# A change to a kernel

A Trainium2 kernel in raw Bass. Each change is traced through the code before it is run; then its result is given, and at the end why.

## The inputs

From the reference program:

~~~python
D_MODEL = 1024
BATCH = 1
SEQ = 256
DEPTH = 2
GRID_W = 64
CTX_LEN = 256
HEADS_A = 4
HD_A = 64
VD_A = 2 * HD_A
WIDTH_A = HEADS_A * VD_A
HEADS_B = 4
KV_HEADS_B = 2
REP_B = HEADS_B // KV_HEADS_B
HD_B = 64
WIDTH_B = HEADS_B * HD_B
WINDOW = 128
BLOCK = 128
CONV_CH = 256
CONV_K = 31
MIX_WIDTH = WIDTH_A + WIDTH_B + CONV_CH
SEG_QA = HEADS_A * 2 * HD_A
SEG_KA = HEADS_A * 2 * HD_A
SEG_VA = HEADS_A * VD_A
SEG_QB = HEADS_B * HD_B
SEG_KB = KV_HEADS_B * HD_B
SEG_VB = KV_HEADS_B * HD_B
SEG_UC = 2 * CONV_CH
IN_WIDTH = SEG_QA + SEG_KA + SEG_VA + SEG_QB + SEG_KB + SEG_VB + SEG_UC
SPLIT_POINTS = (SEG_QA,
                SEG_QA + SEG_KA,
                SEG_QA + SEG_KA + SEG_VA,
                SEG_QA + SEG_KA + SEG_VA + SEG_QB,
                SEG_QA + SEG_KA + SEG_VA + SEG_QB + SEG_KB,
                SEG_QA + SEG_KA + SEG_VA + SEG_QB + SEG_KB + SEG_VB)
N_EXPERTS = 16
N_GROUPS = 4
EXPERTS_PER_GROUP = N_EXPERTS // N_GROUPS
TOP_K = 2
def setup_inputs(seed: int = 0) -> dict:
    key = jax.random.key(seed)
    ks = jax.random.split(key, 24)
    D = D_MODEL
    def nrm(k, shape, s):
        return jax.random.normal(k, shape, jnp.float32) * s
    return {
        'x': nrm(ks[0], (BATCH, SEQ, D), 1.0),
        'c': nrm(ks[1], (BATCH, D), 1.0),
        'ctx': nrm(ks[2], (BATCH, CTX_LEN, D), 1.0),
        'c_ctx': nrm(ks[3], (D,), 1.0),
        'w_ada': nrm(ks[4], (DEPTH, D, 6 * D), 0.5 * D ** -0.5),
        'b_ada': nrm(ks[5], (DEPTH, 6 * D), 0.02),
        'g_mix': 1.0 + nrm(ks[6], (DEPTH, D), 0.05),
        'w_in': nrm(ks[7], (DEPTH, D, IN_WIDTH), D ** -0.5),
        'diff_lambda': nrm(ks[8], (DEPTH, 4, HD_A), 0.1),
        'diff_norm_g': 1.0 + nrm(ks[9], (DEPTH, VD_A), 0.05),
        'attn_sink': nrm(ks[10], (DEPTH, HEADS_B), 0.5),
        'conv_w': nrm(ks[11], (DEPTH, CONV_K, CONV_CH), CONV_K ** -0.5),
        'conv_b': nrm(ks[12], (DEPTH, CONV_CH), 0.02),
        'conv_ln_g': 1.0 + nrm(ks[13], (DEPTH, CONV_CH), 0.05),
        'conv_ln_b': nrm(ks[14], (DEPTH, CONV_CH), 0.02),
        'w_out': nrm(ks[15], (DEPTH, MIX_WIDTH, D), MIX_WIDTH ** -0.5),
        'g_ffn': 1.0 + nrm(ks[16], (DEPTH, D), 0.05),
        'router_w': nrm(ks[17], (D, N_EXPERTS), D ** -0.5),
        'router_bias': nrm(ks[18], (N_EXPERTS,), 0.01),
        'w1': nrm(ks[19], (DEPTH, N_EXPERTS, D, EXPERT_FF), D ** -0.5),
        'w3': nrm(ks[20], (DEPTH, N_EXPERTS, D, EXPERT_FF), D ** -0.5),
        'w2': nrm(ks[21], (DEPTH, N_EXPERTS, EXPERT_FF, D), EXPERT_FF ** -0.5),
        'g_final': 1.0 + nrm(ks[22], (D,), 0.05),
    }
def setup_inputs(seed=0):
    import zlib
    import numpy as np
    out = dict(_drawn_inputs(seed))
    spreads = {}
    factors = {'diff_lambda': 2.881,
     'attn_sink': 25.563,
     'conv_b': 6.345,
     'conv_ln_g': 3.389,
     'conv_ln_b': 8.0,
     'diff_norm_g': 3.422}
    for name, (base, spread) in spreads.items():
        noise = np.random.default_rng([zlib.crc32(name.encode()), seed]).standard_normal(out[name].shape)
        drawn = base * np.exp(spread * noise) if base else spread * noise
        out[name] = jnp.asarray(drawn.astype(out[name].dtype))
    for name, factor in factors.items():
        out[name] = (out[name] * factor).astype(out[name].dtype)
    return out
~~~

## The kernel

This version passes the check below. Parts that the changes do not touch are left out, as marked.

~~~python
import math
from contextlib import ExitStack
import concourse.bass as bass
import numpy as np
from concourse import mybir
P = 128
D = 1024
KD = D // P
S_LAT = 256
S_CTX = 256
TOK = S_LAT + S_CTX
TILES = TOK // P
DEPTH = 2
GRID_W = 64
HD = 64
BLK_A, BLK_B = 4, 2
BLK = BLK_A + BLK_B
VW = 512 + 128
CH = 256
KCONV = 31
PADC = KCONV // 2
E_N, E_G, E_F = 16, 4, 512
SLOT = 64
JMAX = TOK // SLOT
EPS = 1e-6
BIG = 1e30
NO_ROW = 1 << 20
WINDOW = 128
CHUNK = 512
ADA_N = 6 * D // CHUNK
IN_N = 5
OUT_N = D // CHUNK
UNITS = ADA_N + IN_N + OUT_N + 3 * E_N
RING = 6
C_ID, C_TRI, C_ONE = 0, 128, 256
C_ROPE = 384
C_MASK = C_ROPE + 2 * 128
C_I16 = C_MASK + 2 * 256
C_I4 = C_I16 + 16
C_TOK = C_I4 + 4
C_W = C_TOK + TILES
def routed(l):
    return TOK if l < DEPTH - 1 else S_LAT
def lambda_init(l):
    return 0.8 - 0.6 * math.exp(-0.3 * l)
# ... lines 46 to 68 left out
    def put(key, banks=range(8), bank=None):
        if bank is None:
            name = tuple(banks)
            bank = name[turn.get(name, 0) % len(name)]
            turn[name] = turn.get(name, 0) + 1
        plan[key] = (bank, uses[bank])
        uses[bank] += 1
# ... lines 76 to 118 left out
def in_jobs(l):
    q_tiles = TILES if l == 0 else 2
    return ([("uc", f) for f in (2, 3, 0, 1)] + [("ka", t) for t in range(TILES)] + [("b", t) for t in range(TILES)]
            + [("va", t) for t in range(TILES)] + [("qa", t) for t in range(q_tiles)])
def units_of(l):
    return [(i, u) for i in range(TILES if l == 0 else 2) for u in range(BLK)]
def t_jobs(l):
    return [(n, m) for n, (_, u) in enumerate(units_of(l)) for m in range(1 if u < BLK_A else 2)]
# ... lines 127 to 139 left out
def hybrid_moe_kernel(nc, A):
    fp32, i32 = mybir.dt.float32, mybir.dt.int32
    ALU, ACT, AX = mybir.AluOpType, mybir.ActivationFunctionType, mybir.AxisListType
    PLAN, USES = bank_plan()
    ctx = ExitStack()
    with ctx:
        def sb(name, shape, dt=fp32):
            return ctx.enter_context(nc.sbuf_tensor(name, shape, dt))
        def sem(name):
            return ctx.enter_context(nc.semaphore(name))
        def sems(name, n):
            return [sem(f"{name}_{k}") for k in range(n)]
        ring = sb("ring", [P, RING, KD, CHUNK])
        X = sb("X", [P, TILES, D])
        HT = sb("HT", [P, KD, TOK])
        gate = sb("gate", [P, 2, D])
        cst = sb("cst", [P, C_W])
        SC = sb("SC", [P, KD, 32])
        PC = sb("PC", [P, DEPTH, 15])
        NC = sb("NC", [P, DEPTH, 5])
        CW = sb("CW", [P, 2, DEPTH * KCONV])
# ... lines 161 to 165 left out
        AB = sb("AB", [P, 2, 2, KD])
        MCOL = sb("MCOL", [P, 2, 2, KD])
        half = sb("half", [P, 1])
# ... lines 169 to 180 left out
        AW = 2560 + 2 * 3072 + 1024 + 1144 + 1024 + 3840
        area = sb("area", [P, AW])
        at = [0]
        def cut(width, start=None):
            if start is not None:
                at[0] = start
            piece = area[:, at[0]:at[0] + width]
            at[0] += width
            assert at[0] <= AW, at[0]
            return piece
        V = cut(TILES * VW, 0).rearrange("p (t w) -> p t w", t=TILES)
        qT = cut(BLK * TOK).rearrange("p (b t) -> p b t", b=BLK)
        kT = cut(BLK * TOK).rearrange("p (b t) -> p b t", b=BLK)
        G = cut(2 * TOK).rearrange("p (c t) -> p c t", c=2)
        ZP_AT = at[0]
# ... lines 196 to 198 left out
        PB = cut(2048, S1).rearrange("p (b m k) -> p b m k", b=2, m=2)
        aT = cut(1024).rearrange("p (b k) -> p b k", b=2)
        O = [cut(BLK * P), area[:, ZP_AT:ZP_AT + BLK * P]]
        RT = cut(1024, S1).rearrange("p (b k) -> p b k", b=2)
        ST = cut(1024).rearrange("p (b k) -> p b k", b=2)
        bias12 = cut(1024).rearrange("p (b k) -> p b k", b=2)
        mst = cut(512)
        YS = cut(TILES * D, 0).rearrange("p (t d) -> p t d", t=TILES)
        bias0 = cut(512)
        mst0 = cut(512)
        PR = cut(128)
        CR = cut(128)
        CRS = cut(128)
        CWR = cut(256)
        DL = cut(DEPTH * 4 * HD).rearrange("p (l a d) -> p l a d", l=DEPTH, a=4)
        DLP = cut(DEPTH * 2 * HD).rearrange("p (l a d) -> p l a d", l=DEPTH, a=2)
        MR = cut(128)
        SI = cut(512).bitcast(i32)
        BC = cut(2 * 2 * D, 0).rearrange("p (c v d) -> p c v d", c=2, v=2)
        GF = cut(D)
# ... lines 219 to 221 left out
        R_AT = at[0]
        RW = 64
        def rt_tile(width):
            return cut(width)
        e_s, e_b, e_v, e_t, e_eq = (rt_tile(RW).rearrange("p (t e) -> p t e", e=E_N) for _ in range(5))
        oh = [rt_tile(RW).rearrange("p (t e) -> p t e", e=E_N) for _ in range(2)]
        MM = rt_tile(RW).rearrange("p (t e) -> p t e", e=E_N)
# ... lines 229 to 236 left out
        ROWI = rt_tile(2 * TILES).bitcast(i32).rearrange("p (k t) -> p k t", k=2)
# ... lines 238 to 242 left out
        TBi = TBf.bitcast(i32)
        DR = cut(4).bitcast(i32)
        gidx = cut(1).bitcast(i32)
        sidx = cut(1).bitcast(i32)
        xg = cut(D)
        YM_AT = at[0]
        xT = cut(KD * SLOT, 0).rearrange("p (k s) -> p k s", k=KD)
# ... lines 250 to 253 left out
        Y = cut(2 * TILES * D // 2, 0).rearrange("p (k b d) -> p k b d", k=2, b=2)
        GFIN = cut(D, 4096)
        ps = ctx.enter_context(nc.psum_tensor("ps", [P, 8, CHUNK], fp32))
        B_XT, B_GT, B_W13, B_W2 = 0, 1, 2, 3
        modD = nc.dram_tensor("mod_rows", [DEPTH, 2, 6 * D], fp32).ap()
        h2D = [nc.dram_tensor(f"h2_rows_{l}", [routed(l), D], fp32).ap() for l in range(DEPTH)]
        yD = [nc.dram_tensor(f"expert_rows_{l}", [2 * routed(l), D], fp32).ap() for l in range(DEPTH)]
        slotD = [nc.dram_tensor(f"slot_rows_{l}", [SLOT * E_N * JMAX, 4], i32).ap() for l in range(DEPTH)]
# ... lines 262 to 267 left out
        x_in = sem("x_in")
# ... lines 269 to 287 left out
        ln_v = sems("ln_variance", DEPTH)
        ln_r = sems("ln_rstd", DEPTH)
# ... lines 290 to 311 left out
        gath = sems("tokens_gathered", DEPTH)
        xt_full = sems("xT_product", DEPTH)
        xt_rdy = sems("xT_copied", DEPTH)
        gt_full = sems("gT_product", DEPTH)
        gt_rdy = sems("gT_copied", DEPTH)
        w13_full = sems("w13_product", DEPTH)
        si_rdy = sems("silu_made", DEPTH)
        g_rdy = sems("hidden_made", DEPTH)
        w2_full = sems("w2_product", DEPTH)
        y_rdy = sems("y_copied", DEPTH)
        scat = sems("y_scattered", DEPTH)
        y_in = sems("y_in", DEPTH)
        comb = sems("y_added", DEPTH)
        pe_passed = sem("pe_waits_passed")
        pool_passed = sem("pool_waits_passed")
        fin_ss = sem("final_squares")
        fin_rs = sem("final_rstd")
        fin_g = sem("final_gain_in")
        fin_o = sem("final_made")
        stored = sem("output_stored")
        def bank(key):
            return ps[:, PLAN[key][0], :]
        def claim(pe, key):
            b, u = PLAN[key]
            if u:
                pe.wait_ge(evict[b], u)
        def made(ins, key):
            ins.then_inc(full[PLAN[key][0]], 1)
        def wait_made(e, key):
            b, u = PLAN[key]
            e.wait_ge(full[b], u + 1)
        def taken(ins, key):
            ins.then_inc(evict[PLAN[key][0]], 1)
        def wait_taken(e, key):
            b, u = PLAN[key]
            e.wait_ge(evict[b], u + 1)
        def barrier(e, n):
            e.drain().then_inc(phase, 1)
            e.wait_ge(phase, 4 * n)
        def hold(e, semaphore, value, passed):
            e.wait_ge(semaphore, value)
            e.sem_inc(passed, 1)
        def bar(l, k):
            return 6 * l + k
# ... lines 356 to 358 left out
        U_ADA = [0, 1, 2, 3] + [4 + IN_N + k for k in range(8)]
        U_IN = {"uc": 4, "ka": 5, "b": 6, "va": 7, "qa": 8}
        IN_COL = {"qa": 0, "ka": 1, "va": 2, "b": 3, "uc": 4}
        U_OUT = 4 + IN_N + 8
        U_MOE = U_OUT + OUT_N
        def slot(l, n):
            return (UNITS * l + n) % RING
        def use(l, n):
            return (UNITS * l + n) // RING
        def arrived(e, l, n):
            e.wait_ge(ring_full[slot(l, n)], 16 * (use(l, n) + 1))
# ... lines 370 to 373 left out
        w2_v = A["w2"].rearrange("l e (k p) n -> l e p k n", p=P)
        block = ctx.enter_context(nc.Block())
        @block.sync
        def _(sp):
            def load(l, n, src):
                if use(l, n):
                    sp.wait_ge(ring_free[slot(l, n)], use(l, n))
                sp.dma_start(ring[:, slot(l, n)], src).then_inc(ring_full[slot(l, n)], 16)
            for l in range(DEPTH):
                order = sorted([(U_ADA[j], w_ada_v[l, :, :, j * CHUNK:(j + 1) * CHUNK]) for j in range(ADA_N)]
                               + [(U_IN[s], w_in_v[l, :, :, IN_COL[s] * CHUNK:(IN_COL[s] + 1) * CHUNK]) for s in U_IN]
                               + [(U_OUT + h, w_out_v[l, :, :, h * CHUNK:(h + 1) * CHUNK]) for h in range(OUT_N)],
                               key=lambda x: x[0])
                for n, src in order:
                    load(l, n, src)
                with sp.Fori(0, E_N // 2) as i:
                    for q in range(2):
                        e = 2 * i + q
                        for w in range(3):
                            n = U_MOE + 3 * q + w
                            sp.wait_ge(ring_free[slot(l, n)], i + use(l, n))
                            dst = ring[:, slot(l, n)]
                            if w < 2:
                                src = w13_v[w][l, bass.ds(e, 1)].squeeze(0)
                            else:
                                src = w2_v[l, bass.ds(e, 1)].squeeze(0)
                                dst = dst.rearrange("p k n -> p (k n)").rearrange("p (k n) -> p k n", k=4)
                            sp.dma_start(dst, src).then_inc(ring_full[slot(l, n)], 16)
        @block.gpsimd
        def _(pool):
            g = nc.gpsimd
            g.memset(half[:], -0.5)
            g.memset(SC[:], 0.0)
            sv = SI.rearrange("p (r w) -> p r w", w=4)
            g.memset(sv, 0)
            pool.drain()
            g.memset(sv[:, :, 1:2], NO_ROW)
            pool.drain().then_inc(setup, 1)
            pool.wait_ge(setup, 1)
            for l in range(DEPTH):
                pool.dma_start(slotD[l].rearrange("(p r) w -> p (r w)", p=SLOT), SI[0:SLOT, :]).then_inc(si_out, 16)
            def rsqrt(out, s_, m_, n):
                g.tensor_scalar(m_, s_, 1.0 / n, EPS, ALU.mult, ALU.add)
                pool.drain()
                return g.tensor_tensor(out, m_, half[:].to_broadcast(list(out.shape)), ALU.pow)
            for l in range(DEPTH):
                nq = TILES if l == 0 else 2
                conds = 2 if l == 0 else 1
                def load_bias(dst, q):
                    for j in range(4):
                        col = (4 * q + j) * CHUNK
                        pool.dma_start(dst[32 * j:32 * j + 32, :],
                                       A["b_ada"][l:l + 1, col:col + CHUNK].broadcast_to([32, CHUNK])).then_inc(bias_in[l], 16)
                def store_mod(src, q):
                    pool.wait_ge(mod_sb[l], q + 1)
                    for j in range(4):
                        col = (4 * q + j) * CHUNK
                        pool.dma_start(modD[l, :, col:col + CHUNK], src[32 * j:32 * j + 2, :]).then_inc(mod_out[l][q], 16)
                load_bias(bias0, 0)
                pool.wait_ge(ss_done[l], 1)
# ... lines 434 to 441 left out
                barrier(pool, bar(l, 1))
                g.memset(zpad[:, :, :, 0:PADC], 0.0)
                g.memset(zpad[:, :, :, PADC + S_LAT:], 0.0).then_inc(pads[l], 1)
                load_bias(bias12[:, 0], 1)
                load_bias(bias12[:, 1], 2)
                store_mod(mst, 1)
                pool.wait_ge(ln_v[l], 1)
                n_ln = TOK if l == 0 else S_LAT
                g.tensor_tensor(G[:, 1, 0:n_ln], G[:, 0, 0:n_ln], half[:].to_broadcast([P, n_ln]), ALU.pow).then_inc(ln_r[l], 1)
                store_mod(mst, 2)
                for q in (1, 2):
                    pool.wait_ge(mod_out[l][q], 64)
                barrier(pool, bar(l, 2))
                for cnd in range(conds):
                    pool.dma_start(gate[:, cnd], modD[l, cnd:cnd + 1, 2 * D:3 * D].broadcast_to([P, D])).then_inc(gate_in[l], 16)
# ... lines 457 to 468 left out
                for k in range(2):
                    for i in range(nq):
                        pool.indirect_dma_start(slotD[l], bass.IndirectOffsetOnAxis(ap=ROWI[:, k, i:i + 1], axis=0),
                                                PLi[:, k, i, :], None).then_inc(slot_out[l], 16)
                pool.wait_ge(slot_out[l], 16 * 2 * nq)
                pool.dma_start(TBi[0:SLOT, :], slotD[l].rearrange("(p r) w -> p (r w)", p=SLOT)).then_inc(tb_in[l], 16)
                barrier(pool, bar(l, 4))
                for cnd in range(conds):
                    pool.dma_start(gate[:, cnd], modD[l, cnd:cnd + 1, 5 * D:6 * D].broadcast_to([P, D])).then_inc(gate_in[l], 16)
                g.memset(DR[0:SLOT, :], NO_ROW)
                g.memset(ym[0:SLOT, :], 0.0)
                pool.drain().then_inc(init_m[l], 1)
                pool.wait_ge(tb_in[l], 16)
                pool.wait_ge(h2_out[l], 16 * nq)
                done = pool.alloc_register(f"pool_blocks_{l}")
                pool.reg_mov(done, 0)
                def scatter(b):
                    g.tensor_copy(sidx[0:SLOT, :], DR[0:SLOT, bass.ds((b + 2) % 4, 1)])
                    pool.drain()
                    pool.indirect_dma_start(yD[l], bass.IndirectOffsetOnAxis(ap=sidx[0:SLOT, :], axis=0), ym[0:SLOT, :], None,
                                            bounds_check=2 * routed(l) - 1, oob_is_err=False).then_inc(scat[l], 16)
                def step(col):
                    b = pool.snap(done)
                    hold(pool, xt_full[l], b + 1, pool_passed)
                    pool.reg_add(done, done, 1)
                    g.tensor_copy(gidx[0:SLOT, :], TBi[0:SLOT, bass.ds(4 * col, 1)])
                    g.tensor_copy(DR[0:SLOT, bass.ds(b % 4, 1)], TBi[0:SLOT, bass.ds(4 * col + 1, 1)])
                    pool.drain()
                    pool.indirect_dma_start(xg[0:SLOT, :], None, h2D[l], bass.IndirectOffsetOnAxis(ap=gidx[0:SLOT, :], axis=0)).then_inc(gath[l], 16)
                    hold(pool, y_rdy[l], b + 1, pool_passed)
                    scatter(b)
                with pool.Fori(0, E_N) as e:
                    blocks = pool.value_load(nb[0:1, bass.ds(e, 1)], min_val=0, max_val=JMAX)
                    step(e * JMAX)
                    with pool.If(blocks > 1):
                        with pool.Fori(1, blocks) as j:
                            step(e * JMAX + j)
                b = pool.snap(done)
                hold(pool, y_rdy[l], b + 1, pool_passed)
                scatter(b)
                hold(pool, y_rdy[l], b + 2, pool_passed)
                scatter(b + 1)
                hold(pool, scat[l], 16 * b + 32, pool_passed)
                barrier(pool, bar(l, 5))
                y_v = yD[l].rearrange("(k t p) d -> p k t d", k=2, p=P)
# ... lines 514 to 525 left out
        def _(act):
# ... lines 527 to 529 left out
            def par(dst, src):
                act.dma_start(dst, src).then_inc(par_in, 16)
# ... lines 532 to 537 left out
            par(CWR[0:DEPTH * KCONV, :], A["conv_w"].rearrange("l k c -> (l k) c"))
            par(DL.rearrange("p l a d -> p (l a d)"),
                A["diff_lambda"].rearrange("l a d -> (l a d)").rearrange("(o n) -> o n", o=1).broadcast_to([P, DEPTH * 4 * HD]))
            par(rw[:], A["router_w"].rearrange("(k p) e -> p k e", p=P))
            par(rb[:], A["router_bias"].rearrange("(o n) -> o n", o=1).broadcast_to([P, E_N]))
            par(sink[:].rearrange("p l h -> p (l h)"), A["attn_sink"].rearrange("l h -> (l h)").rearrange("(o n) -> o n", o=1).broadcast_to([P, DEPTH * 4]))
            act.dma_start(X[:, 0:2], A["x"].rearrange("b (t p) d -> p (b t) d", p=P)).then_inc(x_in, 16)
            act.dma_start(X[:, 2:4], A["ctx"].rearrange("b (t p) d -> p (b t) d", p=P)).then_inc(x_in, 16)
            act.wait_ge(par_in, 16 * N_PAR)
            s.activation(CRS[0:16, :], CR[0:16, :], ACT.Silu).then_inc(c_silu, 1)
            act.wait_ge(lam_sum, 1)
            s.activation(lamx[:], lamx[:], ACT.Exp).then_inc(lam_exp, 1)
            for l in range(DEPTH):
                nq = TILES if l == 0 else 2
                n_ln = TOK if l == 0 else S_LAT
                if l == 0:
                    act.wait_ge(x_in, 32)
                for t in range(TILES):
                    last = s.activation(YS[:, t], X[:, t], ACT.Square, accum_out=ss[:, t:t + 1])
# ... lines 557 to 568 left out
                def st_free(job):
                    k = staged.index(job)
                    if k >= 2:
                        wait_made(act, ("inT", l) + staged[k - 2])
                def copy_T(job):
                    seg, t = job
                    key = ("inT", l) + job
                    wait_made(act, key)
                    src = bank(key).rearrange("p (b t) -> p b t", b=4)
                    cols = slice(t * P, (t + 1) * P)
                    if seg == "b":
                        if t < 2 or l == 0:
                            s.activation(qT[:, 4:6, cols], src[:, 0:2], ACT.Identity)
                        last = s.activation(kT[:, 4:6, cols], src[:, 2:4], ACT.Identity)
                    else:
                        last = s.activation((qT if seg == "qa" else kT)[:, 0:4, cols], src, ACT.Identity)
                    taken(last, key)
                prev = None
                for job in in_jobs(l):
# ... lines 588 to 598 left out
                    elif seg in ("ka", "qa") and t >= 2:
                        wait_made(act, key)
                        st_free(job)
                        taken(s.activation(stg, bank(key), ACT.Identity), key)
                    elif seg == "b" and t >= 2:
                        wait_made(act, key)
                        st_free(job)
                        if l == 0:
                            s.activation(stg[:, 0:256], bank(key)[:, 0:256], ACT.Identity)
                        for a in range(2):
                            s.activation(stg[:, 256 + a * 64:].rearrange("p (j d) -> p j d", d=64)[:, 0::2],
                                         bank(key)[:, 256:384].rearrange("p (j d) -> p j d", d=64), ACT.Identity)
                        taken(s.activation(V[:, t, 512:640], bank(key)[:, 384:512], ACT.Identity), key)
                    if prev:
                        copy_T(prev)
                    prev = job if job in staged else None
                if prev:
                    copy_T(prev)
                act.wait_ge(ln_d[l], 1)
                s.activation(G[:, :, 0:n_ln], acc[:, :, 0:n_ln], ACT.Square).then_inc(ln_sq[l], 1)
                act.wait_ge(ln_n[l], 1)
                for c2 in range(2):
                    last = s.activation(G[:, c2, 0:n_ln], acc[:, c2, 0:n_ln], ACT.Exp, bias=NC[:, l, 2 + c2:3 + c2], scale=NC[:, l, c2:c2 + 1])
                last.then_inc(ln_e[l], 1)
                barrier(act, bar(l, 2))
                units, tj = units_of(l), t_jobs(l)
                def exps(n):
                    i, u = units[n]
                    kw = TOK if i < 2 else S_CTX
                    b = n % 2
                    act.wait_ge(nm_done[l], n + 1)
# ... lines 630 to 644 left out
                def copy_aT(k):
                    n, m = tj[k]
                    kw = TOK if units[n][0] < 2 else S_CTX
                    key = ("T", l, k)
                    wait_made(act, key)
                    if k >= 2:
                        wait_made(act, ("O", l, k - 2))
                    taken(s.activation(aT[:, k % 2, 0:kw], bank(key)[:, 0:kw], ACT.Identity), key)
                def mixed(i):
                    cols = slice(i * P, (i + 1) * P)
                    wait_made(act, ("MA", l, i))
                    taken(s.activation(HT[:, 0:4, cols], bank(("MA", l, i)).rearrange("p (b t) -> p b t", b=4), ACT.Identity,
                                       scale=NC[:, l, 4:5]), ("MA", l, i))
                    wait_made(act, ("MB", l, i))
                    taken(s.activation(HT[:, 4:6, cols], bank(("MB", l, i))[:, 0:256].rearrange("p (b t) -> p b t", b=2), ACT.Identity), ("MB", l, i))
# ... lines 660 to 667 left out
                def second(i):
                    act.wait_ge(x_add[l], i + 1)
                    s.activation(H2[:, i], X[:, i], ACT.Square, accum_out=ss[:, i:i + 1]).then_inc(ss2[l], 1)
                def route(i):
                    act.wait_ge(h2_done[l], i + 1)
                    act.dma_start(h2D[l].rearrange("(t p) d -> t p d", p=P)[i], H2[:, i]).then_inc(h2_out[l], 16)
                    for h in range(2):
                        key = ("h2T", l, i, h)
                        wait_made(act, key)
                        if i:
                            wait_made(act, ("rt", l, i - 1))
                        taken(s.activation(hTr[:, 4 * h:4 * h + 4], bank(key).rearrange("p (b t) -> p b t", b=4), ACT.Identity), key)
                    key = ("rt", l, i)
                    wait_made(act, key)
                    taken(s.activation(e_t[:, i], bank(key)[:, 0:E_N], ACT.Exp, scale=-1.0), key)
# ... lines 683 to 688 left out
                barrier(act, bar(l, 4))
                act.wait_ge(nb_ready[l], 1)
                done = act.alloc_register(f"act_blocks_{l}")
                act.reg_mov(done, 0)
                def step():
                    b = act.snap(done)
                    act.wait_ge(xt_full[l], b + 2)
                    s.activation(xT.rearrange("p k s -> p (k s)"), ps[:, B_XT, :], ACT.Identity).then_inc(xt_rdy[l], 1)
                    act.wait_ge(w13_full[l], b + 1)
                    s.activation(sg[0:SLOT, :], ps[0:SLOT, B_W13, :], ACT.Silu).then_inc(si_rdy[l], 1)
                    act.reg_add(done, done, 1)
                with act.Fori(0, E_N) as e:
                    blocks = act.value_load(nb[0:1, bass.ds(e, 1)], min_val=0, max_val=JMAX)
                    step()
                    with act.If(blocks > 1):
# ... lines 704 to 717 left out
        def _(dve):
# ... lines 719 to 740 left out
            for l in range(DEPTH):
# ... lines 742 to 745 left out
                def mod_rows(q, bias, dst):
                    key = ("ada", l, q)
                    wait_made(dve, key)
                    dve.wait_ge(bias_in[l], 64 * (1 if q == 0 else 3))
                    if q == 2:
                        dve.wait_ge(mod_out[l][1], 64)
                    taken(v.tensor_tensor(dst, bank(key), bias, ALU.add), key)
                    dve.drain().then_inc(mod_sb[l], 1)
# ... lines 754 to 789 left out
                def conv(n):
                    for _ in range(n):
                        next(taps, None)
# ... lines 793 to 847 left out
                for c2 in range(2):
                    last = v.scalar_tensor_tensor(acc[:, c2, 0:n_ln], bank(key)[:, 0:n_ln], -1.0 / CH, acc[:, c2, 0:n_ln], ALU.mult, ALU.add)
                taken(last, key)
                dve.drain().then_inc(ln_d[l], 1)
                mod_rows(1, bias12[:, 0], mst)
                key = ("var", l)
                wait_made(dve, key)
                taken(v.tensor_scalar(G[:, 0, 0:n_ln], bank(key)[:, 0:n_ln], 1.0 / CH, EPS, ALU.mult, ALU.add), key)
                dve.drain().then_inc(ln_v[l], 1)
                dve.wait_ge(ln_r[l], 1)
                for c2 in range(2):
                    last = v.tensor_tensor(acc[:, c2, 0:n_ln], acc[:, c2, 0:n_ln], G[:, 1, 0:n_ln], ALU.mult)
                last.then_inc(ln_n[l], 1)
                mod_rows(2, bias12[:, 1], mst)
                dve.wait_ge(ln_e[l], 1)
                v.tensor_scalar(G[:, :, 0:n_ln], G[:, :, 0:n_ln], 1.0, None, ALU.add)
                for c2 in range(2):
                    v.tensor_scalar(acc[:, c2, 0:n_ln], acc[:, c2, 0:n_ln], PC[:, l, 11 + c2:12 + c2], PC[:, l, 13 + c2:14 + c2], ALU.mult, ALU.add)
                dve.drain()
                v.reciprocal(G[:, :, 0:n_ln], G[:, :, 0:n_ln])
                dve.drain()
                wait_made(dve, ("in", l) + in_jobs(l)[-1])
                v.tensor_tensor(HT[:, 6:8, 0:n_ln], acc[:, :, 0:n_ln], G[:, :, 0:n_ln], ALU.mult)
                barrier(dve, bar(l, 2))
                units, tj = units_of(l), t_jobs(l)
# ... lines 873 to 899 left out
                def probs(n):
# ... lines 901 to 910 left out
                    else:
                        dve.wait_ge(ex_done[l], sum(1 for _, x_ in units[:n + 1] if x_ >= BLK_A))
                        v.tensor_tensor(sums[:, b], sums[:, b], es[:, b], ALU.add)
                        dve.drain()
                        v.reciprocal(rec[:, n % 4], sums[:, b]).then_inc(pr_done[l], 1)
                def take_o(k):
                    n, m = tj[k]
# ... lines 918 to 929 left out
                def head_norm(i):
                    dve.wait_ge(o_rs[l], i + 1)
                    oa = O[i % 2][:, 0:512].rearrange("p (h d) -> p h d", h=4)
                    v.tensor_tensor(oa, oa, rs4[:, i % 2].unsqueeze(2).to_broadcast([P, 4, P]), ALU.mult).then_inc(o_done[l], 1)
                for st_ in attention_steps(l):
                    if st_[0] == "S":
# ... lines 936 to 947 left out
                def add_out(i):
                    cnd = i // 2
                    if i == 0:
                        dve.wait_ge(gate_in[l], 16 * conds)
                    for h in range(OUT_N):
                        key = ("wo", l, i, h)
                        wait_made(dve, key)
                        taken(v.tensor_tensor(tmp[:, h], bank(key), gate[:, cnd, h * CHUNK:(h + 1) * CHUNK], ALU.mult), key)
                    dve.drain()
                    v.tensor_tensor(X[:, i], X[:, i], tmp.rearrange("p b k -> p (b k)"), ALU.add)
                    dve.drain().then_inc(x_add[l], 1)
                def make_h2(i):
                    cnd = i // 2
                    dve.wait_ge(rs2[l], i + 1)
                    v.scalar_tensor_tensor(H2[:, i], X[:, i], rstd[:, i:i + 1], BC[:, cnd, 1], ALU.mult, ALU.mult)
                    dve.drain()
                    v.tensor_tensor(H2[:, i], H2[:, i], BC[:, cnd, 0], ALU.add).then_inc(h2_done[l], 1)
# ... lines 965 to 973 left out
                def T3(x_, n=E_N):
                    return x_[:, 0:nq]
                def over(x_, n):
                    return x_[:, 0:nq].unsqueeze(2).to_broadcast([P, nq, n])
                def consts(c0, n):
                    return cst[:, c0:c0 + n].unsqueeze(1).to_broadcast([P, nq, n])
# ... lines 980 to 1001 left out
                def first_max(val, n, c_iota, mxv, eq, cand, low, out):
                    v.tensor_reduce(mxv[:, 0:nq], T3(val), AX.X, ALU.max)
                    dve.drain()
                    v.tensor_tensor(T3(eq), T3(val), over(mxv, n), ALU.is_ge)
                    dve.drain()
                    v.scalar_tensor_tensor(T3(cand), T3(eq), -float(n), consts(c_iota, n), ALU.mult, ALU.add)
                    dve.drain()
                    v.tensor_reduce(low[:, 0:nq], T3(cand), AX.X, ALU.min)
                    dve.drain()
                    v.tensor_tensor(T3(out), T3(cand), over(low, n), ALU.is_equal)
                    dve.drain()
# ... lines 1013 to 1049 left out
                dve.drain()
                v.tensor_scalar(nbi[0:1, :], nbi[0:1, :], float(SLOT - 1), None, ALU.add)
                v.tensor_scalar(ji[:, :, 0:nq], rki[:, :, 0:nq], 6, None, ALU.arith_shift_right)
                v.tensor_scalar(pi[:, :, 0:nq], rki[:, :, 0:nq], SLOT - 1, None, ALU.bitwise_and)
                dve.drain()
                v.tensor_scalar(nb[0:1, :], nbi[0:1, :], 6, None, ALU.arith_shift_right)
# ... lines 1056 to 1060 left out
                v.tensor_scalar(ROWI[:, :, 0:nq], rowf[:, :, 0:nq], float(E_N * JMAX), None, ALU.add)
                dve.drain().then_inc(pl_done[l], 1)
                barrier(dve, bar(l, 4))
                dve.drain().then_inc(nb_ready[l], 1)
                dve.wait_ge(init_m[l], 1)
                dve.wait_ge(tb_in[l], 16)
                dve.sem_inc(y_rdy[l], 2)
                done = dve.alloc_register(f"dve_blocks_{l}")
                dve.reg_mov(done, 0)
                def copy_gT(b):
                    dve.wait_ge(gt_full[l], b)
                    v.tensor_copy(gT.rearrange("p k s -> p (k s)"), ps[:, B_GT, 0:4 * SLOT]).then_inc(gt_rdy[l], 1)
                def copy_y(b):
                    dve.wait_ge(w2_full[l], b)
                    dve.wait_ge(scat[l], 16 * b + 16)
                    v.tensor_copy(ym[0:SLOT, 0:CHUNK], ps[0:SLOT, B_W2, :])
                    v.tensor_copy(ym[0:SLOT, CHUNK:D], ps[SLOT:P, B_W2, :]).then_inc(y_rdy[l], 1)
                def step(col, first=False):
                    b = dve.snap(done)
                    if not first:
                        copy_gT(b)
                    dve.wait_ge(si_rdy[l], b + 1)
                    v.scalar_tensor_tensor(gg[0:SLOT, :], sg[0:SLOT, :], TBf[0:SLOT, bass.ds(4 * col + 2, 1)], ps[SLOT:P, B_W13, :],
                                           ALU.mult, ALU.mult).then_inc(g_rdy[l], 1)
                    if not first:
                        copy_y(b)
                    dve.reg_add(done, done, 1)
                def expert(e, first=False):
                    blocks = dve.value_load(nb[0:1, bass.ds(e, 1)], min_val=0, max_val=JMAX)
                    step(e * JMAX, first)
                    with dve.If(blocks > 1):
                        with dve.Fori(1, blocks) as j:
                            step(e * JMAX + j)
# ... lines 1094 to 1116 left out
        def _(pe):
            t_ = nc.tensor
            def mm(out, lhsT, rhs, first, last_):
                return t_.matmul(out, lhsT, rhs, start=first, stop=last_)
            pe.wait_ge(cst_in, 16)
# ... lines 1122 to 1130 left out
            def ada(l, q):
                key = ("ada", l, q)
                claim(pe, key)
                for j in range(4):
                    arrived(pe, l, U_ADA[4 * q + j])
                for k in range(KD):
                    for j in range(4):
                        last = mm(bank(key)[32 * j:32 * j + 32, :], SC[:, k], ring[:, slot(l, U_ADA[4 * q + j]), k], k == 0, k == KD - 1)
                made(last, key)
                for j in range(4):
                    pe.drain().then_inc(ring_free[slot(l, U_ADA[4 * q + j])], 1)
            for l in range(DEPTH):
# ... lines 1143 to 1159 left out
                def transposes(job):
                    key = ("inT", l) + job
                    wait_taken(pe, ("in", l) + job)
                    claim(pe, key)
                    stg = ST[:, staged.index(job) % 2]
                    for b in range(2 if job[0] == "b" and job[1] >= 2 and l else 0, 4):
                        last = t_.transpose(bank(key)[:, b * P:(b + 1) * P], stg[:, b * P:(b + 1) * P], ident)
                    made(last, key)
# ... lines 1168 to 1290 left out
                def gT_product(b, free=()):
                    hold(pe, g_rdy[l], b, pe_passed)
                    for k in range(4):
                        last = t_.transpose(ps[:, B_GT, k * SLOT:(k + 1) * SLOT], gg[0:SLOT, k * P:(k + 1) * P], ident[0:SLOT, 0:SLOT])
                        if k < len(free):
                            last.then_inc(ring_free[free[k]], 1)
                    last.then_inc(gt_full[l], 1)
                def w2_product(b, sl, until=None):
                    pe.wait_ge(gt_rdy[l], b)
                    pe.wait_ge(y_rdy[l], b + 1)
                    if until is not None:
                        pe.wait_ge(ring_full[sl], until)
                    w = ring[:, sl].rearrange("p k n -> p (k n)").rearrange("p (k n) -> p k n", k=4)
                    for k in range(4):
                        for h in range(2):
                            last = mm(ps[64 * h:64 * h + 64, B_W2, :], gT[:, k], w[:, k, h * CHUNK:(h + 1) * CHUNK], k == 0, k == 3)
                    last.then_inc(w2_full[l], 1)
                def step(slots, prev_slot, waits, free=(), first=False):
                    b = pe.snap(done)
                    hold(pe, gath[l], 16 * b + 16, pe_passed)
                    for k in range(KD):
                        last = t_.transpose(ps[:, B_XT, k * SLOT:(k + 1) * SLOT], xg[0:SLOT, k * P:(k + 1) * P], ident[0:SLOT, 0:SLOT])
                        if k < len(free):
                            last.then_inc(ring_free[free[k]], 1)
                    last.then_inc(xt_full[l], 1)
                    if not first:
                        gT_product(b)
                    pe.wait_ge(xt_rdy[l], b + 1)
                    if waits:
                        for q in range(2):
                            pe.wait_ge(ring_full[slots[q]], waits[q])
                    for k in range(KD):
                        for h in range(2):
                            last = mm(ps[64 * h:64 * h + 64, B_W13, :], xT[:, k], ring[:, slots[h], k], k == 0, k == KD - 1)
                    last.then_inc(w13_full[l], 1)
                    if not first:
                        w2_product(b, prev_slot, waits[2] if waits else None)
                    pe.reg_add(done, done, 1)
                def expert(i, q, first=False):
                    e = 2 * i + q
                    n = [U_MOE + 3 * q + w for w in range(3)]
                    sl = [slot(l, x_) for x_ in n]
                    waits = [16 * (use(l, x_) + i) + 16 for x_ in n[:2]]
                    before = n[0] - 1
                    waits.append(16 * (use(l, before) + i) + 16)
                    free = []
                    if not first:
                        free = [slot(l, n[0] - 3), slot(l, n[0] - 2)]
                        if not (isinstance(i, int) and e < 2):
                            free.append(slot(l, n[0] - 4))
                    blocks = pe.value_load(nb[0:1, bass.ds(e, 1)], min_val=0, max_val=JMAX)
                    step(sl, slot(l, before), waits, free, first)
                    with pe.If(blocks > 1):
                        hold(pe, ring_full[sl[2]], 16 * (use(l, n[2]) + i) + 16, pe_passed)
                        with pe.Fori(1, blocks):
                            step(sl, sl[2], None)
# ... lines 1347 to 1358 left out
N_PAR = 2 + 5 * DEPTH + 5
_NAMES = ["x", "c", "ctx", "c_ctx", "w_ada", "b_ada", "g_mix", "w_in", "diff_lambda", "diff_norm_g", "attn_sink", "conv_w", "conv_b",
          "conv_ln_g", "conv_ln_b", "w_out", "g_ffn", "router_w", "router_bias", "w1", "w3", "w2", "g_final"]
def kernel(**inputs):
# ... lines 1363 to 1365 left out
    arrays, A = {}, {}
    for name in _NAMES:
        a = np.ascontiguousarray(inputs[name])
        arrays[f"in_{name}"] = a
        A[name] = nc.dram_tensor(f"in_{name}", a.shape, mybir.dt.from_np(a.dtype), kind="ExternalInput").ap()
    arrays["in_cst"] = constants()
    A["cst"] = nc.dram_tensor("in_cst", arrays["in_cst"].shape, mybir.dt.float32, kind="ExternalInput").ap()
    A["out"] = nc.dram_tensor("out", (1, S_LAT, D), mybir.dt.float32, kind="ExternalOutput").ap()
# ... lines 1374 to 1376 left out
~~~

## The check

Each version is built for the chip and then run in the instruction-level simulator with its race detector on. The run must end, and the outputs must be finite and agree with the reference within bounds. A version can fail by a data race, a semaphore race, a deadlock, NaN or inf, wrong values, a read of memory that it has not written, or a refusal by the build. The simulator fills memory that was never written with NaN and refuses most reads of bytes that still belong to an earlier tile.

## Change 1, to the kernel above

~~~diff
--- before.py
+++ after.py
@@ -322,6 +322,9 @@
         scat = sems("y_scattered", DEPTH)
         y_in = sems("y_in", DEPTH)
         comb = sems("y_added", DEPTH)
+        pool_chain = sem("pool_chain")
+        gidx_set = sems("gather_rows_set", DEPTH)
+        sidx_set = sems("scatter_rows_set", DEPTH)
         pe_passed = sem("pe_waits_passed")
         pool_passed = sem("pool_waits_passed")
         fin_ss = sem("final_squares")
@@ -379,6 +382,8 @@
                 if use(l, n):
                     sp.wait_ge(ring_free[slot(l, n)], use(l, n))
                 sp.dma_start(ring[:, slot(l, n)], src).then_inc(ring_full[slot(l, n)], 16)
+            sp.dma_start(X[:, 0:2], A["x"].rearrange("b (t p) d -> p (b t) d", p=P)).then_inc(x_in, 16)
+            sp.dma_start(X[:, 2:4], A["ctx"].rearrange("b (t p) d -> p (b t) d", p=P)).then_inc(x_in, 16)
             for l in range(DEPTH):
                 order = sorted([(U_ADA[j], w_ada_v[l, :, :, j * CHUNK:(j + 1) * CHUNK]) for j in range(ADA_N)]
                                + [(U_IN[s], w_in_v[l, :, :, IN_COL[s] * CHUNK:(IN_COL[s] + 1) * CHUNK]) for s in U_IN]
@@ -402,19 +407,22 @@
         @block.gpsimd
         def _(pool):
             g = nc.gpsimd
+            chain = [0]
+            def link(ins):
+                chain[0] += 1
+                ins.then_inc(pool_chain, 1)
+                pool.wait_ge(pool_chain, chain[0])
             g.memset(half[:], -0.5)
             g.memset(SC[:], 0.0)
             sv = SI.rearrange("p (r w) -> p r w", w=4)
-            g.memset(sv, 0)
-            pool.drain()
+            link(g.memset(sv, 0))
             g.memset(sv[:, :, 1:2], NO_ROW)
             pool.drain().then_inc(setup, 1)
             pool.wait_ge(setup, 1)
             for l in range(DEPTH):
                 pool.dma_start(slotD[l].rearrange("(p r) w -> p (r w)", p=SLOT), SI[0:SLOT, :]).then_inc(si_out, 16)
             def rsqrt(out, s_, m_, n):
-                g.tensor_scalar(m_, s_, 1.0 / n, EPS, ALU.mult, ALU.add)
-                pool.drain()
+                link(g.tensor_scalar(m_, s_, 1.0 / n, EPS, ALU.mult, ALU.add))
                 return g.tensor_tensor(out, m_, half[:].to_broadcast(list(out.shape)), ALU.pow)
             for l in range(DEPTH):
                 nq = TILES if l == 0 else 2
@@ -445,9 +453,6 @@
                 load_bias(bias12[:, 0], 1)
                 load_bias(bias12[:, 1], 2)
                 store_mod(mst, 1)
-                pool.wait_ge(ln_v[l], 1)
-                n_ln = TOK if l == 0 else S_LAT
-                g.tensor_tensor(G[:, 1, 0:n_ln], G[:, 0, 0:n_ln], half[:].to_broadcast([P, n_ln]), ALU.pow).then_inc(ln_r[l], 1)
                 store_mod(mst, 2)
                 for q in (1, 2):
                     pool.wait_ge(mod_out[l][q], 64)
@@ -483,17 +488,17 @@
                 done = pool.alloc_register(f"pool_blocks_{l}")
                 pool.reg_mov(done, 0)
                 def scatter(b):
-                    g.tensor_copy(sidx[0:SLOT, :], DR[0:SLOT, bass.ds((b + 2) % 4, 1)])
-                    pool.drain()
+                    g.tensor_copy(sidx[0:SLOT, :], DR[0:SLOT, bass.ds((b + 2) % 4, 1)]).then_inc(sidx_set[l], 1)
+                    hold(pool, sidx_set[l], b + 1, pool_passed)
                     pool.indirect_dma_start(yD[l], bass.IndirectOffsetOnAxis(ap=sidx[0:SLOT, :], axis=0), ym[0:SLOT, :], None,
                                             bounds_check=2 * routed(l) - 1, oob_is_err=False).then_inc(scat[l], 16)
                 def step(col):
                     b = pool.snap(done)
                     hold(pool, xt_full[l], b + 1, pool_passed)
                     pool.reg_add(done, done, 1)
-                    g.tensor_copy(gidx[0:SLOT, :], TBi[0:SLOT, bass.ds(4 * col, 1)])
-                    g.tensor_copy(DR[0:SLOT, bass.ds(b % 4, 1)], TBi[0:SLOT, bass.ds(4 * col + 1, 1)])
-                    pool.drain()
+                    g.tensor_copy(gidx[0:SLOT, :], TBi[0:SLOT, bass.ds(4 * col, 1)]).then_inc(gidx_set[l], 1)
+                    g.tensor_copy(DR[0:SLOT, bass.ds(b % 4, 1)], TBi[0:SLOT, bass.ds(4 * col + 1, 1)]).then_inc(gidx_set[l], 1)
+                    hold(pool, gidx_set[l], 2 * b + 2, pool_passed)
                     pool.indirect_dma_start(xg[0:SLOT, :], None, h2D[l], bass.IndirectOffsetOnAxis(ap=gidx[0:SLOT, :], axis=0)).then_inc(gath[l], 16)
                     hold(pool, y_rdy[l], b + 1, pool_passed)
                     scatter(b)
@@ -541,8 +546,6 @@
             par(rw[:], A["router_w"].rearrange("(k p) e -> p k e", p=P))
             par(rb[:], A["router_bias"].rearrange("(o n) -> o n", o=1).broadcast_to([P, E_N]))
             par(sink[:].rearrange("p l h -> p (l h)"), A["attn_sink"].rearrange("l h -> (l h)").rearrange("(o n) -> o n", o=1).broadcast_to([P, DEPTH * 4]))
-            act.dma_start(X[:, 0:2], A["x"].rearrange("b (t p) d -> p (b t) d", p=P)).then_inc(x_in, 16)
-            act.dma_start(X[:, 2:4], A["ctx"].rearrange("b (t p) d -> p (b t) d", p=P)).then_inc(x_in, 16)
             act.wait_ge(par_in, 16 * N_PAR)
             s.activation(CRS[0:16, :], CR[0:16, :], ACT.Silu).then_inc(c_silu, 1)
             act.wait_ge(lam_sum, 1)
@@ -616,6 +619,8 @@
                     copy_T(prev)
                 act.wait_ge(ln_d[l], 1)
                 s.activation(G[:, :, 0:n_ln], acc[:, :, 0:n_ln], ACT.Square).then_inc(ln_sq[l], 1)
+                act.wait_ge(ln_v[l], 1)
+                s.activation(G[:, 1, 0:n_ln], G[:, 0, 0:n_ln], ACT.Sqrt).then_inc(ln_r[l], 1)
                 act.wait_ge(ln_n[l], 1)
                 for c2 in range(2):
                     last = s.activation(G[:, c2, 0:n_ln], acc[:, c2, 0:n_ln], ACT.Exp, bias=NC[:, l, 2 + c2:3 + c2], scale=NC[:, l, c2:c2 + 1])
@@ -692,8 +697,6 @@
                 act.reg_mov(done, 0)
                 def step():
                     b = act.snap(done)
-                    act.wait_ge(xt_full[l], b + 2)
-                    s.activation(xT.rearrange("p k s -> p (k s)"), ps[:, B_XT, :], ACT.Identity).then_inc(xt_rdy[l], 1)
                     act.wait_ge(w13_full[l], b + 1)
                     s.activation(sg[0:SLOT, :], ps[0:SLOT, B_W13, :], ACT.Silu).then_inc(si_rdy[l], 1)
                     act.reg_add(done, done, 1)
@@ -855,6 +858,8 @@
                 taken(v.tensor_scalar(G[:, 0, 0:n_ln], bank(key)[:, 0:n_ln], 1.0 / CH, EPS, ALU.mult, ALU.add), key)
                 dve.drain().then_inc(ln_v[l], 1)
                 dve.wait_ge(ln_r[l], 1)
+                v.reciprocal(G[:, 1, 0:n_ln], G[:, 1, 0:n_ln])
+                dve.drain()
                 for c2 in range(2):
                     last = v.tensor_tensor(acc[:, c2, 0:n_ln], acc[:, c2, 0:n_ln], G[:, 1, 0:n_ln], ALU.mult)
                 last.then_inc(ln_n[l], 1)
@@ -1077,6 +1082,8 @@
                     v.tensor_copy(ym[0:SLOT, CHUNK:D], ps[SLOT:P, B_W2, :]).then_inc(y_rdy[l], 1)
                 def step(col, first=False):
                     b = dve.snap(done)
+                    dve.wait_ge(xt_full[l], b + 2)
+                    v.tensor_copy(xT.rearrange("p k s -> p (k s)"), ps[:, B_XT, :]).then_inc(xt_rdy[l], 1)
                     if not first:
                         copy_gT(b)
                     dve.wait_ge(si_rdy[l], b + 1)
~~~

### Trace

1. Inventory in diff order.
   - New semaphores: `pool_chain` (one), `gidx_set` and `sidx_set` (one per layer).
   - The two `X` loads move from the ACT queue to the SP queue, still on `x_in`.
   - `link` replaces the drain after `memset(sv, 0)` and the drain inside `rsqrt`.
   - Pool loses its `ln_v` wait and the `pow` into `G[:, 1]`.
   - `scatter` and `step` on Pool swap drains for `sidx_set` and `gidx_set` counts.
   - ACT gains `Sqrt` from `G[:, 0]` to `G[:, 1]` and loses the copy of bank `B_XT` to `xT`.
   - DVE gains `reciprocal(G[:, 1])` with a drain, and the `xT` copy with `xt_full` and `xt_rdy`.

2. Does the `X` load keep its meaning on SP? The destinations `X[:, 0:2]` and `X[:, 2:4]` and both increments of 16 are unchanged. ACT waits `x_in` for 32, the sum of both, so no partial count from one transfer can pass. SP has no wait before them, and ring loads follow into other memory. `par_in` never counted these two, so `N_PAR` stands.

3. `link`: each call adds one to the Python counter, attaches one increment and waits for that total. Its printed calls are in Python-unrolled code: the `sv` memset gives 1, then each `rsqrt` gives the next number. No further link increment is issued before the previous wait passes. The `sv` zero fill therefore completes before the `NO_ROW` column is written.
   `half` and `SC` lose the first drain, yet `pool.drain().then_inc(setup, 1)` comes after both and before any `rsqrt`. In `rsqrt`, `m_` is complete when `pow` reads it, which the Trainium skill's GPSIMD page accepts as the needed completion wait.

4. Layer norm, producer side. ACT squares `acc` into both halves of `G` and raises `ln_sq`. DVE waits for `("var", l)`, so the products that read those squares are done, then writes `G[:, 0]`, drains and raises `ln_v`. ACT waits for `ln_v` 1 before `Sqrt`. Overwriting the old squares in `G[:, 1]` is thus behind the matmul that read them.

5. Layer norm, consumer side. `Sqrt` raises `ln_r` on completion, DVE waits for it, takes the reciprocal in place, drains, and multiplies `acc` by it. 1/sqrt(v) equals the earlier v to the power -0.5, and v is a variance plus `EPS`, so no zero enters. Both halves of `G` are overwritten by ACT's `Exp` only after `ln_n`, attached to the second DVE multiply on a strict FIFO engine. `Sqrt` itself has ended before `ln_r`, so its read of `G[:, 0]` is also behind.
   Is a bare drain before a dependent DVE read enough? The drain here is an explicit instruction that waits for idle, unlike the implicit flush warned about for back-to-back operations. That closes it.

6. Can the new ACT wait lock? ACT formerly went straight to `ln_n`, which lies after `ln_v` on DVE, so ACT evicts nothing later than before. Between `ln_d` and `ln_v`, DVE runs `mod_rows(1, ...)`, which needs `bias_in` 192. Pool issues those loads before `store_mod(mst, 1)`. After that Pool no longer waits for `ln_v`, goes to `store_mod(mst, 2)`, and waits `mod_sb` 3. DVE's second use of `mst` waits for `mod_out[l][1]` 64. Nothing in this chain needs the removed Pool work.

7. Gather counts. Trip b=0: two copies raise `gidx_set` to 2, hold wants 2. Trip b=1: 4 and 4. Trip b=20: 42 and 42. The next pair cannot be issued before the hold passes, so the total is exact, and both `gidx` and the new `DR` column have landed.
   Overwriting `gidx` while gather b-1 still needs it? `hold(pool, xt_full[l], b + 1, ...)` follows the transposes of b-1, which waited for `gath` 16b.

8. Scatter counts. In-loop scatters b=0..N-1 raise `sidx_set` to b+1 and the hold wants b+1. After the loop, `scatter(b)` with b=N wants N+1, and `scatter(b + 1)` wants N+2; both match.
   `DR`: trip b writes column b%4, while scatter b reads (b+2)%4, written at b-2 or by the initial memset, which `pool.drain()` finished. Column b%4 was last read by scatter b-2, completed by its own hold.

9. Is `sidx` overwritten under an outstanding scatter? For b of 2 or more, `y_rdy` b+1 comes from `copy_y(b-1)`, which waited for `scat` 16b, so scatter b-1 is over. For b=1, `y_rdy` 2 is met by `dve.sem_inc(y_rdy[l], 2)`, so scatter 0 has no completion wait. Did the removed drain close that? An engine drain waits for Pool.
   The index read made by Pool's descriptor generation sits ahead of the two `gidx_set` copies in Pool's queue, and the hold waits for these copies. The skill does not say exactly when an indirect DMA has consumed its offsets. Both columns involved (2 and 3) hold `NO_ROW`, so values cannot change. A small doubt remains on how the detector dates that read.

10. `xT` on DVE, first trip b=0. Pool's `hold` for `xt_full` 1 means one count exists before any block; its source is left out and unchanged. PE transposes block 0, making 2; DVE waits for 2, copies 512 columns of bank 0, raises `xt_rdy` to 1. PE waits for 1 and runs the w13 matmuls. ACT waits `w13_full` 1, and DVE waits `si_rdy` 1. Good.

11. Middle trip b=5. PE transposes (count 7), then `gT_product(5)` needs `g_rdy` 5 from DVE's trip 4. DVE waits 7, copies, then `copy_gT(5)` waits `gt_full` 5, and PE then waits `xt_rdy` 6. Gather 5 follows scatter 4, which needs `y_rdy` 5 from `copy_y(3)`, a DVE trip already done. `copy_y(5)` needs `scat` 96, from scatter 5, which needs `y_rdy` 6 from `copy_y(4)`. No cycle.
   Last trip N-1 waits N+1, the count after N transposes; the tails on PE and DVE are left out, but they need no further `xT` copy.

12. Hazards of the moved copy. `xT` of b-1 is read by PE until `w13_full` b; DVE passed `si_rdy` b, raised after that count. Bank 0 is rewritten only after PE waited `xt_rdy`. The copy reads PSUM and writes fp32 SBUF, legal for VectorE.
    ACT lost its `xt_full` wait: is `sg` still safe? `w13_full` b+1 follows `gT_product(b)`, which held `g_rdy` b, DVE's read of the older `sg`.
    At entry DVE has passed `barrier(dve, bar(l, 4))`, so older uses of the area at offset 0 are behind.

13. The weighing: the counts match on first, middle and last trips, and no wait cycle appears. The riskiest access is DVE's write of `xT`, closed by `dve.wait_ge(si_rdy[l], b + 1)` of the previous trip and `xt_full` b+2. The residual risk is `sidx` at b=1, then unseen lines. A pass is expected.

Verdict before the run: it passes the check (chance of passing: 87 in 100).

### Result

The version failed with a data race.

~~~text
RaceCondition: Single-core race (core 0)
WRITE(area) without proper synchronization with prior op READ(area) that updates y_scattered_0 to 16, but this WRITE only waited on y_scattered_0 >= 0.
Prior Instruction I-409 :  PL DMACopy out=[dt.float32@expert_rows_0_set:[[1024, 1024], [1, 1024]]] in=[dt.float32@area_set+1792:[[15736, 64], [1, 1024]], dt.int32@area_set+12581:[[15736, 64], [1, 1]], R[Pool_val_1023_407]] queue=qPoolDynamic mode=Copy oob_is_err=False cce_op=AluOpType.bypass single_packet=False ant_dge_precooked=False  update:S[y_scattered_0]+=16
Current Instruction I-461 :  PL TensorCopy out=[dt.int32@area_set+12581:[[15736, 64], [1, 1]]] in=[dt.int32@area_set:R[Pool_tmp_470][[15736, 64], [1, 1]]]  update:S[scatter_rows_set_0]++1
~~~

## Trying a fix

Step 9 names it: I-461, the `sidx` copy of scatter 1 (column 12581), overwrites offsets that DMA I-409, scatter 0, reads. `y_rdy` 2 comes from the initial `sem_inc`, hence "waited on y_scattered_0 >= 0". Equal `NO_ROW` values do not order accesses; a `scat` wait before the copy does.

~~~diff
--- before.py
+++ after.py
@@ -489,4 +489,5 @@
                 pool.reg_mov(done, 0)
                 def scatter(b):
+                    hold(pool, scat[l], 16 * b, pool_passed)
                     g.tensor_copy(sidx[0:SLOT, :], DR[0:SLOT, bass.ds((b + 2) % 4, 1)]).then_inc(sidx_set[l], 1)
                     hold(pool, sidx_set[l], b + 1, pool_passed)
~~~

Before scatter b exactly b scatters have been issued, so the wait for 16b means that all of them have landed: 0, 16, 32, and 16N and 16N + 16 in the tail. No later scatter can fill the count. From b=2 on, `copy_y(b - 1)` already waited for that value, so no cycle arises; at b=1 scatter 0 depends on nothing later. The main risk is a second fault in later trips or layer 1 that this one hid. Chance of passing: 88 in 100.

The patched version passed the check.

The run bears out the cause: with scatter b's index copy held until `scat` reaches 16b, the race is gone, and none that it hid shows in later trips or in layer 1; the patched version was not run on a chip. The patch cures the fault for the check. It gives up only the overlap of scatter 1, its index copy included, with scatter 0, since later trips already had that order through `copy_y`.

## Why change 1 failed

The deciding rule: an index column that a DMA reads may be rewritten only behind something that orders that read. The DMA's completion, which `scat` marks here, always does; counts on later copies do not.

Before the change, `pool.drain()` in `step` stood between the two scatters and is the likely protection; the new `gidx_set` count covers only the two copies. The passing kernel had no `scat` wait for scatter 1 in the printed lines either.

A chip is not harmed here, by the code (not run): scatter 0 copies `DR` column 2 and scatter 1 column 3, and both still hold `NO_ROW` from the memset.

On a chip. Only the checker objects to this; by the code and the pages no harm to the result on a chip follows (not run).

The trace in hindsight. Step 9 found the exact place: "so scatter 0 has no completion wait." It then let the race go on two grounds that do not answer a race detector: queue position before the `gidx_set` copies, and equal values.

The first assumed that completing later Pool copies orders the DMA's read of `sidx`. The second concerns results, while the check also fails unordered accesses to the same bytes.

Its remark that a drain waits for Pool does not show that the removed drain was idle for the check.

Step 13 then ranked the `xT` write as riskiest and left as a residual risk the one access with no closing line, which the patched version supplies. The recounted numbers in steps 6 to 8, 10 and 11 hold.

To carry over. When a drain on the issuing engine is replaced by counts on its compute copies, check each buffer an outstanding DMA reads, index columns included, for what still orders its read before the next write, such as a wait on that DMA's own semaphore, made directly or through another engine, above all on the first trips where a pre-credited semaphore lets waits pass.
